# A change to a kernel

A Trainium2 kernel in Tile. Each change is traced through the code before it is run; then its result is given, and at the end why.

## The inputs

From the reference program:

~~~python
D_MODEL = 1024
BATCH = 1
SEQ = 256
DEPTH = 2
N_MIXERS = 4
HEAD_DIM = 64
Q_BLOCK = 128
D_FF = 2816
EPS = 1e-6
NEG = -1e30
FORCE = 1e9
NSA_HQ = 16
NSA_HKV = 4
CMP_BLOCK = 32
CMP_STRIDE = 16
CMP_HIDDEN = 256
SEL_BLOCK = 64
SEL_TOPK = 16
NSA_WINDOW = 512
NSA_IN = NSA_HQ * HEAD_DIM + 6 * NSA_HKV * HEAD_DIM + 3 * NSA_HQ
DIFF_H = 8
DIFF_IN = 3 * DIFF_H * 2 * HEAD_DIM
GDN_H = 8
GDN_DK = 128
GDN_DV = 128
GDN_CONV = 4
GDN_CHUNK = 64
GDN_QKV = GDN_H * (2 * GDN_DK + GDN_DV)
GDN_IN = GDN_QKV + 2 * GDN_H + GDN_H * GDN_DV
SWA_HQ = 16
SWA_HKV = 4
SWA_WINDOW = 128
SWA_IN = (SWA_HQ + 2 * SWA_HKV) * HEAD_DIM
kernel_name = "hybrid_nsa_diff_gdn_swa_macaron"
f32 = jnp.float32
~~~

The reference program's inputs, by name, type and shape:

~~~text
x: float32 [1, 256, 1024]
ffn1_norm: float32 [2, 1024]
ffn1_w_in: float32 [2, 1024, 5632]
ffn1_w_out: float32 [2, 2816, 1024]
mix_norm: float32 [2, 1024]
ffn2_norm: float32 [2, 1024]
ffn2_w_in: float32 [2, 1024, 5632]
ffn2_w_out: float32 [2, 2816, 1024]
nsa_w_in: float32 [1, 1024, 2608]
nsa_w_out: float32 [1, 1024, 1024]
nsa_q_norm: float32 [1, 64]
nsa_k_norm: float32 [1, 3, 64]
nsa_cmp_pos: float32 [1, 2, 32, 64]
nsa_cmp_w1: float32 [1, 2, 2048, 256]
nsa_cmp_w2: float32 [1, 2, 256, 64]
diff_w_in: float32 [1, 1024, 3072]
diff_w_out: float32 [1, 1024, 1024]
diff_q_norm: float32 [1, 64]
diff_k_norm: float32 [1, 64]
diff_lambda: float32 [1, 4, 64]
diff_subln: float32 [1, 128]
gdn_w_in: float32 [0, 1024, 4112]
gdn_w_out: float32 [0, 1024, 1024]
gdn_conv_w: float32 [0, 4, 3072]
gdn_a_log: float32 [0, 8]
gdn_dt_bias: float32 [0, 8]
gdn_o_norm: float32 [0, 128]
swa_w_in: float32 [0, 1024, 1536]
swa_w_out: float32 [0, 1024, 1024]
swa_q_norm: float32 [0, 64]
swa_k_norm: float32 [0, 64]
swa_sinks: float32 [0, 16]
~~~

## The kernel

This version passes the check below.

~~~python
import math
from contextlib import ExitStack
import numpy as np
import concourse.bass as bass
import concourse.tile as tile
from concourse import mybir
from concourse._compat import with_exitstack
F32 = mybir.dt.float32
F32R = mybir.dt.float32r
I32 = mybir.dt.int32
AF = mybir.ActivationFunctionType
ALU = mybir.AluOpType
AX = mybir.AxisListType
P = 128
D = 1024
S = 256
KT = D // P
FF = 2816
NPAIR = FF // 256
EPS = 1e-6
DH = 64
HQ = 16
HKV = 4
NCMP = 16
BIG = 1e35
C_ID = 0
C_DP = 128
C_DC = 384
C_SL = 416
C_HM = 432
C_RV = 440
C_W = 442
def _shape_constants():
    c = np.zeros((P, C_W), np.float32)
    c[:, C_ID:C_ID + P] = np.eye(P)
    t = np.arange(P)[:, None]
    s = np.arange(256)[None, :]
    c[:, C_DP:C_DP + 256] = np.where(s <= t + P, t + P - s, BIG)
    c[:, C_SL:C_SL + HQ] = 2.0 ** (-8.0 * np.arange(1, HQ + 1) / HQ)
    n = np.arange(NCMP)[None, :]
    for tb in range(2):
        dist = (tb * P + t) - (16 * n + 31)
        c[:, C_DC + tb * NCMP:C_DC + (tb + 1) * NCMP] = np.where((dist >= 0) & (n < NCMP - 1), dist, BIG)
        c[:, C_RV + tb] = (tb * P + t[:, 0] >= 31)
    for h in range(8):
        c[h * NCMP:(h + 1) * NCMP, C_HM + h] = 1.0
    return c
class Stream:
    def __init__(self, nc, wp, rb, sb):
        self.nc, self.wp, self.chunks = nc, wp, []
        self.rb, self.ahead = rb, sb - 1
        self.raw, self.split = {}, {}
        self.nl = self.ns = self.i = 0
        self.done = 0
        self.eager = True
        self.pool = 0
    def _load(self):
        i = self.nl
        raw = self.wp["raw"].tile([P, 2048], F32, tag="raw", name=f"raw{i}")
        self.chunks[i][2](raw)
        self.raw[i] = raw
        self.nl += 1
    def _piece(self, step):
        i = self.ns
        _, w, _, split = self.chunks[i]
        raw = self.raw[i]
        if split:
            if self.done == 0:
                self.split[i] = (self.wp["hi"].tile([P, 2048], F32R, tag="hi", name=f"whi{i}"),
                                 self.wp["lo"].tile([P, 2048], F32R, tag="lo", name=f"wlo{i}"))
            hi, lo = self.split[i]
            a, b = self.done, min(w, self.done + step)
            self.nc.scalar.copy(hi[:, a:b], raw[:, a:b])
            m = b - int((b - a) * self.pool) // 64 * 64
            self.nc.vector.tensor_tensor(lo[:, a:m], raw[:, a:m], hi[:, a:m].bitcast(F32), op=ALU.subtract)
            if m < b:
                self.nc.gpsimd.tensor_tensor(lo[:, m:b], raw[:, m:b], hi[:, m:b].bitcast(F32), op=ALU.subtract)
            self.done = b
        else:
            self.split[i] = (raw, None)
            self.done = w
        if self.done == w:
            self.raw.pop(i)
            self.ns += 1
            self.done = 0
        self.loads()
    def loads(self):
        while self.nl < min(len(self.chunks), self.ns + self.rb):
            self._load()
    def pump(self, n=1, step=2048):
        self.loads()
        while n > 0 and self.ns < min(len(self.chunks), self.i + self.ahead):
            self._piece(step)
            n -= 1
    def next(self, key):
        i = self.i
        assert self.chunks[i][0] == key, (self.chunks[i][0], key)
        while self.ns <= i:
            self._piece(2048)
        self.i += 1
        if self.eager:
            self.pump(99)
        return self.split.pop(i)
@with_exitstack
def trunk_kernel(ctx, tc, x, ffn1_norm, ffn1_w_in, ffn1_w_out, mix_norm, ffn2_norm, ffn2_w_in, ffn2_w_out,
                 nsa_w_in, nsa_w_out, nsa_q_norm, nsa_k_norm, nsa_cmp_pos, nsa_cmp_w1, nsa_cmp_w2,
                 diff_w_in, diff_w_out, diff_q_norm, diff_k_norm, diff_lambda, diff_subln, consts, out):
    nc = tc.nc
    pool = lambda name, bufs, **kw: ctx.enter_context(tc.tile_pool(name=name, bufs=bufs, **kw))
    cp = pool("cp", 1)
    xp = pool("xp", 1)
    wp = {k: pool("w" + k, 3) for k in ("raw", "hi", "lo")}
    wk = pool("wk", 2)
    bp = pool("bp", 1)
    tp = pool("tp", 2)
    pp = pool("pp", 1, space=bass.MemoryType.PSUM)
    B = [pp.tile([P, 512], F32, name=f"bank{i}") for i in range(8)]
    uid = [0]
    def nm(s):
        uid[0] += 1
        return f"{s}_{uid[0]}"
    def t8(name, dt=F32):
        return bp.tile([P, 2048], dt, tag="t8", bufs=5, name=nm(name))
    def t2(name, w=512, dt=F32):
        return wk.tile([P, 512], dt, tag="t2", bufs=8, name=nm(name))[:, :w]
    def t3(name, w=768):
        return wk.tile([P, 768], F32, tag="t3", bufs=4, name=nm(name))[:, :w]
    def tiny(name, w):
        return tp.tile([P, 32], F32, tag="tiny", bufs=24, name=nm(name))[:, :w]
    def halves(ap, n):
        return ap.rearrange("p (a b) -> p a b", a=n)
    x_nat = t8("xnat").rearrange("p (b d) -> p b d", b=2)
    xsrc = x[0].rearrange("(b p) d -> p b d", p=P)
    cst = cp.tile([P, C_W], F32, name="cst")
    rows_a = cp.tile([48, P], F32, name="rows_a")
    rows_b = cp.tile([40, P], F32, name="rows_b")
    gcol = cp.tile([P, 96], F32, name="gcol")
    w2sb = cp.tile([P, 2, 2, DH], F32, name="w2sb")
    lam = cp.tile([P, 256], F32, name="lam")
    gk = cp.tile([P, 4], F32, name="gk")
    gsub = cp.tile([P, 1], F32, name="gsub")
    nlam = cp.tile([P, 1], F32, name="nlam")
    POOLN = nc.vector
    lam_init = 0.8 - 0.6 * math.exp(-0.3)
    ident = cst[:, C_ID:C_ID + P]
    dp = cst[:, C_DP:C_DP + 256]
    distc = cst[:, C_DC:C_DC + 32].rearrange("p (b n) -> p b n", b=2)
    slopes = cst[:, C_SL:C_SL + HQ]
    hmask = cst[:, C_HM:C_HM + 8]
    rowv = cst[:, C_RV:C_RV + 2]
    ones = cp.tile([P, 2], F32, name="ones")
    W = Stream(nc, wp, 3, 3)
    def src_cols(key, w, k0, nk, ranges):
        tot = sum(r[1] for r in ranges)
        def fn(raw):
            v = raw[:, :nk * tot].rearrange("p (k f) -> p k f", k=nk)
            o = 0
            for c0, wd in ranges:
                nc.sync.dma_start(v[:, :, o:o + wd],
                                  w[k0 * P:(k0 + nk) * P, c0:c0 + wd].rearrange("(k p) f -> p k f", p=P))
                o += wd
        W.chunks.append((key, nk * tot, fn, True))
    def src_w1(kv, i0):
        def fn(raw):
            v = raw.rearrange("p (i f) -> p i f", i=8)
            for c in range(2):
                r0 = (16 * c + i0) * DH
                nc.sync.dma_start(v[c * DH:(c + 1) * DH],
                                  nsa_cmp_w1[0, kv, r0:r0 + 8 * DH, :].rearrange("(i d) f -> d i f", d=DH))
        W.chunks.append(("w1", 2048, fn, False))
    def plan_ffn(w_in, w_out):
        for p in range(NPAIR):
            for k0 in (0, 4):
                src_cols("in", w_in, k0, 4, [(256 * p, 256), (FF + 256 * p, 256)])
            if p:
                src_cols("out", w_out, 2 * (p - 1), 2, [(0, D)])
        src_cols("out", w_out, 2 * (NPAIR - 1), 2, [(0, D)])
    def plan_proj(key, w, ranges, split):
        k0 = 0
        for nk in split:
            src_cols(key, w, k0, nk, ranges)
            k0 += nk
    def plan_op(w, order):
        for half, hg in order:
            src_cols("op%d%d" % (half, hg), w, 4 * hg, 4, [(512 * half, 512)])
    def first_chunk(raw):
        v = raw.rearrange("p (k c f) -> p k c f", k=4, c=2)
        for k0 in (0, 2):
            for c in range(2):
                nc.sync.dma_start(v[:, k0:k0 + 2, c, :], ffn1_w_in[0, k0 * P:(k0 + 2) * P, c * FF:c * FF + 256].rearrange("(k p) f -> p k f", p=P))
            if k0 == 0:
                nc.sync.dma_start(x_nat[:, :, 512:], xsrc[:, :, 512:])
    plan_ffn(ffn1_w_in[0], ffn1_w_out[0])
    W.chunks[0] = W.chunks[0][:2] + (first_chunk, True)
    wi = nsa_w_in[0]
    plan_proj("kc", wi, [(1024, 512)], (4, 4))
    plan_proj("k", wi, [(1536, 256), (2048, 256)], (4, 4))
    for kv in range(2):
        src_cols("q0", wi, 4 * kv, 4, [(0, 512)])
        src_w1(kv, 0)
        src_w1(kv, 8)
    plan_proj("v", wi, [(1792, 256), (2304, 304)], (3, 3, 2))
    plan_proj("q1", wi, [(512, 512)], (4, 4))
    plan_op(nsa_w_out[0], ((0, 0), (1, 0), (0, 1), (1, 1)))
    plan_ffn(ffn2_w_in[0], ffn2_w_out[0])
    plan_ffn(ffn1_w_in[1], ffn1_w_out[1])
    for key, c0 in (("dk0", 1024), ("dq0", 0), ("dv0", 2048), ("dk1", 1536), ("dq1", 512), ("dv1", 2560)):
        plan_proj(key, diff_w_in[0], [(c0, 512)], (4, 4))
    plan_op(diff_w_out[0], ((0, 0), (1, 0), (0, 1), (1, 1)))
    plan_ffn(ffn2_w_in[1], ffn2_w_out[1])
    nc.sync.dma_start(cst[:, :P], consts[:, :P])
    nc.sync.dma_start(x_nat[:, :, :512], xsrc[:, :, :512])
    nc.scalar.dma_start(rows_a[0:16, :], ffn1_norm.rearrange("l (k p) -> (l k) p", p=P))
    nc.vector.memset(ones, 1.0)
    xT = xp.tile([P, KT, S], F32, name="xT")
    def setup_late():
        for i, g in enumerate((mix_norm, ffn2_norm)):
            nc.sync.dma_start(rows_a[16 + 16 * i:32 + 16 * i, :], g.rearrange("l (k p) -> (l k) p", p=P))
        nc.sync.dma_start(cst[:, P:], consts[:, P:])
        for c in range(2):
            cs = slice(c * DH, (c + 1) * DH)
            nc.sync.dma_start(rows_b[0:1, cs], nsa_q_norm)
            nc.sync.dma_start(rows_b[1:4, cs], nsa_k_norm[0])
            nc.sync.dma_start(rows_b[4:5, cs], diff_q_norm)
            nc.sync.dma_start(rows_b[5:6, cs], diff_k_norm)
            for kv in range(2):
                nc.sync.dma_start(rows_b[8 + 16 * kv:24 + 16 * kv, cs], nsa_cmp_pos[0, kv, 16 * c:16 * c + 16, :])
        nc.sync.dma_start(rows_b[6:7, :], diff_subln)
        nc.sync.dma_start(rows_b[7:8, :], diff_subln)
        nc.sync.dma_start(w2sb, nsa_cmp_w2[0].rearrange("v (c p) d -> p v c d", p=P))
        nc.sync.dma_start(lam, bass.AP(tensor=diff_lambda.tensor, offset=diff_lambda.offset, ap=[[0, P], [1, 256]]))
    def setup_late2(b):
        nc.tensor.transpose(b[:, :48], rows_a, ident[:48, :48])
        nc.vector.tensor_copy(gcol[:, 16:48], b[:, 16:48])
        nc.tensor.transpose(b[:, 64:104], rows_b, ident[:40, :40])
        nc.vector.tensor_copy(gcol[:, 48:88], b[:, 64:104])
        nc.vector.tensor_scalar(gk[:, :3], gcol[:, 49:52], gcol[:, 48:49], -0.125, op0=ALU.mult, op1=ALU.mult)
        nc.vector.tensor_scalar(gk[:, 3:4], gcol[:, 53:54], gcol[:, 52:53], -0.125, op0=ALU.mult, op1=ALU.mult)
        nc.vector.tensor_scalar(gsub, gcol[:, 54:55], 1.0 - lam_init, None, op0=ALU.mult)
    posT = gcol[:, 56:88].rearrange("p (v i) -> p v i", v=2)
    def make_lambda():
        lpr = t2("lpr", 128)
        for c in range(2):
            nc.vector.tensor_tensor(lpr[:, c * DH:(c + 1) * DH], lam[:, 2 * c * DH:(2 * c + 1) * DH],
                                    lam[:, (2 * c + 1) * DH:(2 * c + 2) * DH], op=ALU.mult)
        lsum = tiny("lsum", 2)
        nc.vector.tensor_reduce(lsum, halves(lpr, 2), axis=AX.X, op=ALU.add)
        lexp = tiny("lexp", 2)
        nc.scalar.activation(lexp, lsum, AF.Exp)
        nc.vector.scalar_tensor_tensor(nlam, lexp[:, 1:2], -lam_init, lexp[:, 0:1], op0=ALU.add, op1=ALU.subtract)
    def rsqrt(h, n, out=None, np_=P, eng=None):
        eng = eng or nc.vector
        y, a = out if out is not None else tiny("ry", n)[:np_], tiny("ra", n)[:np_]
        nc.vector.tensor_scalar(a.bitcast(I32), h.bitcast(I32), 1, None, op0=ALU.logical_shift_right)
        nc.vector.tensor_scalar(y.bitcast(I32), a.bitcast(I32), -1, 0x5F3759DF - 0x00400000 + 0x40000000, op0=ALU.mult, op1=ALU.add)
        for _ in range(3):
            eng.tensor_tensor(a, y, y, op=ALU.mult)
            eng.tensor_tensor(a, a, h, op=ALU.mult)
            eng.scalar_tensor_tensor(y, a, 1.5, y, op0=ALU.add, op1=ALU.mult)
        return y
    class Norm:
        def __init__(self, g0):
            self.g0 = g0
            self.hi = xp.tile([P, KT, S], F32R, tag="xhi", name=nm("xhi"))
            self.lo = xp.tile([P, KT, S], F32R, tag="xlo", name=nm("xlo"))
            self.acc = xp.tile([P, 512], F32, tag="acc", bufs=1, name=nm("acc"))
        def bank(self, b, src=None):
            for k in (2 * b, 2 * b + 1):
                g = gcol[:, self.g0 + k:self.g0 + k + 1]
                nc.scalar.activation(self.hi[:, k, :], xT[:, k, :] if src is None else src[:, k - 2 * b], AF.Copy, scale=g)
                nc.vector.scalar_tensor_tensor(self.lo[:, k, :], xT[:, k, :], g, self.hi[:, k, :].bitcast(F32),
                                               op0=ALU.mult, op1=ALU.subtract)
            xb = xT[:, 2 * b:2 * b + 2, :].rearrange("p k t -> p (k t)")
            sq = self.acc if b == 0 else t2("sq")
            if src is None:
                nc.scalar.activation(sq, xb, AF.Square)
            else:
                nc.gpsimd.tensor_tensor(sq, xb, xb, op=ALU.mult)
            if b:
                nc.gpsimd.tensor_tensor(self.acc, self.acc, sq, op=ALU.add)
        def rms(self, ps):
            for tb in range(2):
                for c in range(2):
                    nc.tensor.matmul(ps[:, 2 * tb:2 * tb + 2], self.acc[:, c * S + tb * P:c * S + (tb + 1) * P], ones,
                                     start=(tb == 0 and c == 0), stop=c == 1, skip_group_check=True)
            v = tiny("v", 2)
            nc.vector.tensor_scalar(v, halves(ps[:, 0:4], 2)[:, :, 0], -0.5 / D, -0.5 * EPS, op0=ALU.mult, op1=ALU.add)
            self.r = xp.tile([P, 2], F32, tag="rcol", bufs=2, name=nm("rcol"))
            rsqrt(v, 2, self.r)
        def bcast(self, pb):
            for tb in range(2):
                nc.tensor.matmul(pb[:, tb * P:(tb + 1) * P], self.r[:, tb:tb + 1].to_broadcast([P, P]), ident,
                                 start=tb == 0, stop=True, skip_group_check=True)
            self.rb = xp.tile([P, S], F32, tag="rb", bufs=1, name=nm("rb"))
            nc.vector.tensor_copy(self.rb, pb[:, :S])
    def mm3(ps, wh, wl, xh, xl, start, stop):
        nc.tensor.matmul(ps, wh, xh, start=start, stop=False, skip_group_check=True)
        nc.tensor.matmul(ps, wh, xl, start=False, stop=False, skip_group_check=True)
        nc.tensor.matmul(ps, wl, xh, start=False, stop=stop, skip_group_check=True)
    def residual_bank(b, scale, nxt):
        xb = xT[:, 2 * b:2 * b + 2, :].rearrange("p k t -> p (k t)")
        nc.vector.scalar_tensor_tensor(xb, B[b], scale, xb, op0=ALU.mult, op1=ALU.add)
        nxt.bank(b)
    def ffn(nrm, nxt_g, last=False, first=False):
        hbuf = {}
        xn = None
        def stage1(p):
            gs = [B[4 + 2 * (p % 2)], B[5 + 2 * (p % 2)]]
            for half in range(2):
                hi, lo = W.next("in")
                hv = hi.rearrange("p (k c f) -> p k c f", k=4, c=2)
                lv = lo.rearrange("p (k c f) -> p k c f", k=4, c=2)
                for kk in range(4):
                    k = half * 4 + kk
                    for j in range(2):
                        for c in range(2):
                            mm3(gs[j][:, c * S:(c + 1) * S], hv[:, kk, c, j * P:(j + 1) * P], lv[:, kk, c, j * P:(j + 1) * P],
                                nrm.hi[:, k, :], nrm.lo[:, k, :], k == 0 and c == 0, k == KT - 1)
                    if p == 0 and k == 6:
                        nrm.rms(B[0])
                    if p == 1 and k == 1:
                        nrm.bcast(B[1])
                        evac(0)
        def evac(p):
            gs = [B[4 + 2 * (p % 2)], B[5 + 2 * (p % 2)]]
            hh = halves(t2("hh", 512, F32R), 2)
            hl = halves(t2("hl", 512, F32R), 2)
            ab = [t2("ab"), t2("ab")]
            sh = [t2("sh"), t2("sh")]
            for j in range(2):
                nc.vector.tensor_tensor(halves(ab[j], 2), halves(gs[j], 2), nrm.rb[:, None, :].to_broadcast([P, 2, S]), op=ALU.mult)
            for j in range(2):
                nc.scalar.activation(sh[j][:, :S], ab[j][:, :S], AF.Silu)
            for j in range(2):
                nc.vector.tensor_tensor(sh[j][:, S:], sh[j][:, :S], ab[j][:, S:], op=ALU.mult)
            for j in range(2):
                nc.scalar.copy(hh[:, j, :], sh[j][:, S:])
            for j in range(2):
                nc.vector.tensor_tensor(hl[:, j, :], sh[j][:, S:], hh[:, j, :].bitcast(F32), op=ALU.subtract)
            hbuf[p] = (hh, hl)
        def stage2(p, nxt=None):
            hh, hl = hbuf.pop(p)
            hi, lo = W.next("out")
            hv = hi.rearrange("p (j d) -> p j d", j=2)
            lv = lo.rearrange("p (j d) -> p j d", j=2)
            end = p == NPAIR - 1
            if last:
                for tb in range(2):
                    for ch in range(2):
                        yb = B[2 * tb + ch]
                        for j in range(2):
                            mm3(yb, hh[:, j, tb * P:(tb + 1) * P], hl[:, j, tb * P:(tb + 1) * P],
                                hv[:, j, ch * 512:(ch + 1) * 512], lv[:, j, ch * 512:(ch + 1) * 512],
                                p == 0 and j == 0, end and j == 1)
                        if end:
                            yo = t2("yo")
                            nc.vector.scalar_tensor_tensor(yo, yb, 0.5, xn[:, tb, ch * 512:(ch + 1) * 512],
                                                           op0=ALU.mult, op1=ALU.add)
                            nc.sync.dma_start(out[0, tb * P:(tb + 1) * P, ch * 512:(ch + 1) * 512], yo)
                return
            for d in range(KT):
                for j in range(2):
                    mm3(B[d // 2][:, (d % 2) * S:(d % 2 + 1) * S], hv[:, j, d * P:(d + 1) * P], lv[:, j, d * P:(d + 1) * P],
                        hh[:, j, :], hl[:, j, :], p == 0 and j == 0 and d % 2 == 0, end and j == 1)
                if end and d % 2:
                    residual_bank(d // 2, 0.5, nxt)
        for p in range(NPAIR):
            stage1(p)
            if p:
                evac(p)
            if p == NPAIR - 1 and first:
                setup_late2(B[4 + 2 * ((p + 1) % 2)])
            if p == 0 and last:
                xn = t8("xn").rearrange("p (b d) -> p b d", b=2)
                for tb in range(2):
                    for ch in range(2):
                        pt = B[2 + ch]
                        for kk in range(4):
                            nc.tensor.transpose(pt[:, kk * P:(kk + 1) * P], xT[:, ch * 4 + kk, tb * P:(tb + 1) * P], ident)
                        nc.scalar.copy(xn[:, tb, ch * 512:(ch + 1) * 512], pt)
            if p == 2 and first:
                setup_late()
            if p:
                stage2(p - 1)
        if last:
            stage2(NPAIR - 1)
            return None
        nxt = Norm(nxt_g)
        stage2(NPAIR - 1, nxt)
        return nxt
    def proj(key, nrm, segs, split):
        tot = sum(sg[1] for sg in segs[0])
        k = 0
        for nk in split:
            hi, lo = W.next(key)
            hv = hi[:, :nk * tot].rearrange("p (k f) -> p k f", k=nk)
            lv = lo[:, :nk * tot].rearrange("p (k f) -> p k f", k=nk)
            for kk in range(nk):
                for tb in range(2):
                    o = 0
                    for ps, w, opens in segs[tb]:
                        mm3(ps, nrm.hi[:, k, tb * P:(tb + 1) * P], nrm.lo[:, k, tb * P:(tb + 1) * P],
                            hv[:, kk, o:o + w], lv[:, kk, o:o + w], k == 0 and opens, k == KT - 1)
                        o += w
                yield k
                k += 1
    def full(b):
        return [[(B[b], 512, True)], [(B[b + 1], 512, True)]]
    def qk_norm(b, nrm, r2, outs):
        ss = tiny("ss", 16)
        for tb in range(2):
            sq = t2("qsq")
            nc.scalar.activation(sq, B[b + tb], AF.Square)
            nc.vector.tensor_reduce(ss[:, tb * 8:(tb + 1) * 8], halves(sq, 8), axis=AX.X, op=ALU.add)
        v = tiny("qv", 16)
        for tb in range(2):
            nc.vector.tensor_scalar(v[:, tb * 8:(tb + 1) * 8], ss[:, tb * 8:(tb + 1) * 8], r2[:, tb:tb + 1], -0.5 * EPS,
                                    op0=ALU.mult, op1=ALU.add)
        y = rsqrt(v, 16, eng=POOLN)
        for tb in range(2):
            nc.vector.tensor_scalar(y[:, tb * 8:(tb + 1) * 8], y[:, tb * 8:(tb + 1) * 8], nrm.r[:, tb:tb + 1], None, op0=ALU.mult)
            nc.vector.tensor_tensor(halves(outs[tb], 8), halves(B[b + tb], 8),
                                    y[:, tb * 8:(tb + 1) * 8].unsqueeze(2).to_broadcast([P, 8, DH]), op=ALU.mult)
    def r2_of(nrm):
        r2 = xp.tile([P, 2], F32, tag="r2", bufs=2, name=nm("r2"))
        nc.vector.tensor_tensor(r2, nrm.r, nrm.r, op=ALU.mult)
        nc.vector.tensor_scalar(r2, r2, -0.5 / DH, None, op0=ALU.mult)
        return r2
    def bias_tile(slope):
        b = wk.tile([P, 256], F32, tag="bias", bufs=3, name=nm("bias"))
        nc.gpsimd.tensor_scalar(b, dp, slope, None, op0=ALU.mult)
        return b
    def score_exp(ps, bias, p, mn, sm):
        nc.vector.tensor_tensor_reduce(p, ps, bias, 1.0, 3e38, op0=ALU.add, op1=ALU.min, accum_out=mn)
        nc.scalar.activation(p, p, AF.Exp, bias=mn, scale=-1.0, accum_out=sm)
    def out_proj(half, hg, oh, ol, nxt, scale):
        hi, lo = W.next("op%d%d" % (half, hg))
        hv, lv = halves(hi, 4), halves(lo, 4)
        for jp in range(2):
            for dd in range(4):
                d = half * 4 + dd
                for j in (2 * jp, 2 * jp + 1):
                    mm3(B[d // 2][:, (d % 2) * S:(d % 2 + 1) * S], hv[:, j, dd * P:(dd + 1) * P], lv[:, j, dd * P:(dd + 1) * P],
                        oh[:, 4 * hg + j, :], ol[:, 4 * hg + j, :], hg == 0 and j == 0 and d % 2 == 0, hg == 1 and j == 3)
                if hg == 1 and jp == 1 and d % 2:
                    residual_bank(d // 2, scale, nxt)
                if dd % 2:
                    yield
    def run(gen):
        for _ in gen:
            pass
    class Fill:
        def __init__(self, gen):
            self.gen, self.live = gen, True
        def __call__(self, n=1):
            while self.live and n > 0:
                try:
                    next(self.gen)
                except StopIteration:
                    self.live = False
                n -= 1
    def head_loop(n, qk, chain, tr, pv, fill, counts, mid=None):
        qk(0)
        chain(0)
        if mid:
            mid(0)
        for i in range(n):
            with tc.high_priority(offset=0):
                tr(i)
                if i + 1 < n:
                    qk(i + 1)
                    chain(i + 1)
            W.pump(1, 1024)
            fill(counts[i])
            W.pump(1, 1024)
            with tc.high_priority(offset=0):
                if mid and i + 1 < n:
                    mid(i + 1)
                pv(i)
    NSA_FILL = [2, 2, 2, 2, 2, 2, 2, 1, 2, 2, 2, 2, 2, 2, 1, 1]
    def nsa(nrm, nxt_g):
        for k in proj("kc", nrm, full(4), (4, 4)):
            if k == 5:
                nrm.rms(B[0])
        r = nrm.r
        r2 = r2_of(nrm)
        kcn = t8("kcn").rearrange("p (b h c d) -> p b h c d", b=2, h=8, c=2)
        for tb in range(2):
            nc.scalar.activation(kcn[:, tb], halves(B[4 + tb], 8).unsqueeze(2).to_broadcast([P, 8, 2, DH]), AF.Copy,
                                 scale=r[:, tb:tb + 1])
        kc2 = [bp.tile([P, 16, 65], F32, tag="kc2", bufs=2, name=nm("kc2")) for _ in range(2)]
        for kv in range(2):
            nc.gpsimd.tensor_copy(kc2[kv][:, :, 64], posT[:, kv, :])
            nc.gpsimd.memset(kc2[kv][DH:, :, :64].rearrange("p l (h n) -> p l h n", h=HKV)[:, :, :, 15], 0.0)
        def kc_t(kv, tb):
            pt = B[2 + tb]
            for h in range(HKV):
                nc.tensor.transpose(pt[:, h * P:(h + 1) * P], kcn[:, tb, kv * HKV + h].rearrange("p c d -> p (c d)"), ident)
            dst = kc2[kv][:, :, :64].rearrange("p l (h n) -> p h n l", h=HKV)
            src = pt.rearrange("p (h n l) -> p h n l", h=HKV, l=16)
            nc.scalar.copy(dst[:DH, :, tb * 8:tb * 8 + 8], src[:DH])
            if tb:
                nc.vector.tensor_copy(dst[DH:, :, 7:15], src[DH:])
            else:
                nc.vector.tensor_copy(dst[DH:, :, 0:7], src[DH:, :, 1:8])
        for k in proj("k", nrm, full(6), (4, 4)):
            if k >= 4:
                kc_t((k - 4) // 2, k % 2)
        kn = [t2("kn"), t2("kn")]
        qk_norm(6, nrm, r2, kn)
        kd = t8("kd").rearrange("p (b h c d) -> p b h c d", b=2, h=8, c=2)
        for tb in range(2):
            nc.scalar.copy(kd[:, tb], halves(kn[tb], 8).unsqueeze(2).to_broadcast([P, 8, 2, DH]))
        kTh = t8("kTh", F32R).rearrange("p (h c s) -> p h c s", h=HKV, c=2)
        kTl = t8("kTl", F32R).rearrange("p (h c s) -> p h c s", h=HKV, c=2)
        def k_t(br, tb):
            pt = B[2 + tb]
            for h in range(HKV):
                nc.tensor.transpose(pt[:, h * P:(h + 1) * P], kd[:, tb, br * HKV + h].rearrange("p c d -> p (c d)"), ident)
            dst = kTh[:, :, br, tb * P:(tb + 1) * P]
            nc.scalar.activation(dst, halves(pt, HKV), AF.Copy, scale=gk[:, 1 + br:2 + br])
            nc.vector.scalar_tensor_tensor(kTl[:, :, br, tb * P:(tb + 1) * P], halves(pt, HKV), gk[:, 1 + br:2 + br],
                                           dst.bitcast(F32), op0=ALU.mult, op1=ALU.subtract)
        kcT = bp.tile([P, HKV, 2, NCMP], F32R, tag="kcT", name=nm("kcT"))
        vb = []
        def mlp():
            for kv in range(2):
                for half in range(2):
                    raw, _ = W.next("w1")
                    wv = halves(raw, 8)
                    for c in range(2):
                        for ii in range(8):
                            i = half * 8 + ii
                            nc.tensor.matmul(B[4][:, (kv * 2 + c) * 65:(kv * 2 + c + 1) * 65], wv[:, ii, c * P:(c + 1) * P],
                                             kc2[kv][:, i, :],
                                             start=(kv == 0 and i == 0 and c == 0), stop=i == 15, skip_group_check=True)
                        yield
            hx, hg = t2("hx", 256), t2("hg", 256)
            hb = tiny("hb", 4)
            h65 = B[4][:, :260].rearrange("p (c n) -> p c n", n=65)
            nc.scalar.copy(hb, h65[:, :, 64])
            nc.vector.tensor_tensor(halves(hx, 4), h65[:, :, :64], hb.unsqueeze(2).to_broadcast([P, 4, 64]), op=ALU.add)
            nc.vector.tensor_tensor(hg, hx, hx, op=ALU.mult)
            c0 = math.sqrt(2.0 / math.pi)
            nc.vector.tensor_scalar(hg, hg, c0 * 0.044715, c0, op0=ALU.mult, op1=ALU.add)
            nc.vector.tensor_tensor(hg, hg, hx, op=ALU.mult)
            nc.scalar.activation(hg, hg, AF.Tanh)
            nc.vector.tensor_scalar(hg, hg, 1.0, 0.5, op0=ALU.add, op1=ALU.mult)
            nc.vector.tensor_tensor(hx, hx, hg, op=ALU.mult)
            yield
            pc = B[4][:, 320:448]
            for kv in range(2):
                for c in range(2):
                    nc.tensor.matmul(pc[:DH, kv * DH:(kv + 1) * DH], hx[:, (kv * 2 + c) * DH:(kv * 2 + c + 1) * DH],
                                     w2sb[:, kv, c, :], start=c == 0, stop=c == 1, skip_group_check=True)
            cc, ck = t2("cc", 192), t2("ck", 128)
            nc.vector.tensor_copy(cc[:DH, :P], pc[:DH])
            css = tiny("css", 1)[:DH]
            nc.scalar.activation(cc[:DH, P:], cc[:DH, :DH], AF.Square, accum_out=css)
            cv = tiny("cv", 1)[:DH]
            nc.vector.tensor_scalar(cv, css, -0.5 / DH, -0.5 * EPS, op0=ALU.mult, op1=ALU.add)
            cr = rsqrt(cv, 1, np_=DH, eng=POOLN)
            for c in range(2):
                nc.vector.tensor_scalar(ck[:DH, c * DH:(c + 1) * DH], cc[:DH, :DH], cr[:, 0:1], None, op0=ALU.mult)
            yield
            rr = t2("rr", 256)
            for g in range(2):
                for a in range(2):
                    c0 = (2 * g + a) * NCMP
                    nc.gpsimd.tensor_copy(halves(rr[:DH, g * P + a * DH:g * P + (a + 1) * DH], 4),
                                          ident[:DH, c0:c0 + NCMP].unsqueeze(1).to_broadcast([DH, 4, NCMP]))
            pk = B[5]
            nc.tensor.transpose(pk[:, :DH], ck[:DH], ident[:DH, :DH])
            for g in range(2):
                nc.tensor.matmul(pk[:, (1 + g) * DH:(2 + g) * DH], rr[:DH, g * P:(g + 1) * P], cc[:DH, DH:P],
                                 start=True, stop=True, skip_group_check=True)
            kv_ = halves(pk[:, :DH], HKV)
            nc.scalar.activation(kcT[:, :, 0, :], kv_, AF.Copy, scale=gk[:, 0:1])
            nc.vector.scalar_tensor_tensor(kcT[:, :, 1, :], kv_, gk[:, 0:1], kcT[:, :, 0, :].bitcast(F32),
                                           op0=ALU.mult, op1=ALU.subtract)
            vt_ = bp.tile([P, 2, 8, DH], F32, tag="kc2", bufs=2, name=nm("vb"))
            vb.extend(vt_[:, g] for g in range(2))
            for g in range(2):
                nc.vector.tensor_tensor(vb[g], pk[:, (1 + g) * DH:(2 + g) * DH].unsqueeze(1).to_broadcast([P, 8, DH]),
                                        hmask.unsqueeze(2).to_broadcast([P, 8, DH]), op=ALU.mult)
            yield
        m = mlp()
        for k in proj("q0", nrm, full(0), (4, 4)):
            next(m)
            if k >= 4:
                k_t((k - 4) // 2, k % 2)
        def q_norm(b, dst):
            qn = [t2("qn"), t2("qn")]
            qk_norm(b, nrm, r2, qn)
            qhl = dst.rearrange("p (b h c d) -> p b h c d", b=2, h=8, c=2)
            for tb in range(2):
                t = qhl[:, tb]
                nc.scalar.copy(t[:, :, 0, :], halves(qn[tb], 8))
                nc.vector.tensor_tensor(t[:, :, 1, :], halves(qn[tb], 8), t[:, :, 0, :].bitcast(F32), op=ALU.subtract)
            return qhl
        qT = bp.tile([P, HQ, S], F32R, tag="qT", bufs=1, name=nm("qT"))
        def q_t(qhl, g, tb, hh, pt):
            for h in range(4):
                nc.tensor.transpose(pt[:, h * P:(h + 1) * P],
                                    qhl[:, tb, hh * 4 + h].rearrange("p c d -> p (c d)").bitcast(F32), ident)
            h0 = g * 8 + hh * 4
            (nc.scalar.copy if hh else nc.vector.tensor_copy)(qT[:, h0:h0 + 4, tb * P:(tb + 1) * P], halves(pt, 4))
        qhl0 = q_norm(0, t8("qhl", F32R))
        vsegs = [[(B[2][:, 0:256], 256, True), (B[3][:, 0:304], 304, True)],
                 [(B[2][:, 256:512], 256, False), (B[7][:, 0:304], 304, True)]]
        for k in proj("v", nrm, vsegs, (3, 3, 2)):
            if k in (0, 2, 4):
                next(m)
            if k >= 4:
                j = k - 4
                q_t(qhl0, 0, j % 2, j // 2, B[(6, 0, 1, 6)[j]])
        vn = bp.tile([P, 2, 512], F32, tag="vn", name=nm("vn"))
        gate = bp.tile([P, 2, 48], F32, tag="gate", name=nm("gate"))
        nr = tiny("nr", 2)
        nc.vector.tensor_scalar(nr, r, -1.0, None, op0=ALU.mult)
        for tb in range(2):
            nc.scalar.activation(gate[:, tb, :], B[3 + 4 * tb][:, 256:304], AF.Exp, scale=nr[:, tb:tb + 1])
        for tb in range(2):
            nc.scalar.activation(vn[:, tb, 0:256], B[2][:, tb * 256:(tb + 1) * 256], AF.Copy, scale=r[:, tb:tb + 1])
            nc.scalar.activation(vn[:, tb, 256:512], B[3 + 4 * tb][:, 0:256], AF.Copy, scale=r[:, tb:tb + 1])
        gv = gate.rearrange("p b (h c) -> p b h c", c=3)
        fcg = bp.tile([P, 2, HQ], F32, tag="fcg", name=nm("fcg"))
        o = t8("o").rearrange("p (b f) -> p b f", b=2)
        oh = t8("oh", F32R).rearrange("p (k t) -> p k t", k=KT)
        ol = t8("ol", F32R).rearrange("p (k t) -> p k t", k=KT)
        oc_ = []
        def gates():
            nc.vector.tensor_scalar(gate, gate, 1.0, None, op0=ALU.add)
            nc.vector.reciprocal(gate, gate)
            for tb in range(2):
                nc.vector.tensor_scalar(fcg[:, tb, :], gv[:, tb, :, 0], rowv[:, tb:tb + 1], None, op0=ALU.mult)
        def cmp_group(g):
            pes, fs = [], []
            hs = slice(8 * g, 8 * g + 8)
            for tb in range(2):
                for h in range(8):
                    nc.tensor.matmul(B[tb][:, h * 32:(h + 1) * 32], qT[:, 8 * g + h, tb * P:(tb + 1) * P],
                                     kcT[:, 2 * g + h // 4].rearrange("p c n -> p (c n)"), start=True, stop=True, skip_group_check=True)
            yield
            for tb in range(2):
                pv_ = B[tb][:, :256].rearrange("p (h c n) -> p h c n", h=8, c=2)
                sc = t2("csc", 128)
                sv = halves(sc, 8)
                nc.gpsimd.tensor_tensor(sv, distc[:, tb, None, :].to_broadcast([P, 8, NCMP]),
                                        slopes[:, hs].unsqueeze(2).to_broadcast([P, 8, NCMP]), op=ALU.mult)
                nc.vector.tensor_tensor(sv, pv_[:, :, 0, :], sv, op=ALU.add)
                nc.vector.tensor_tensor(sv, pv_[:, :, 1, :], sv, op=ALU.add)
                mn = tiny("cmn", 8)
                nc.vector.tensor_reduce(mn, sv, axis=AX.X, op=ALU.min)
                nc.vector.tensor_tensor(sv, mn.unsqueeze(2).to_broadcast([P, 8, NCMP]), sv, op=ALU.subtract)
                pe = t2("cpe", 128)
                nc.scalar.activation(pe, sc, AF.Exp)
                sm = tiny("csm", 8)
                nc.vector.tensor_reduce(sm, halves(pe, 8), axis=AX.X, op=ALU.add)
                f = tiny("cf", 8)
                nc.vector.reciprocal(f, sm)
                nc.vector.tensor_tensor(f, f, fcg[:, tb, hs], op=ALU.mult)
                pes.append(pe)
                fs.append(f)
                yield
            for tb in range(2):
                nc.tensor.transpose(B[tb][:, 256:384], pes[tb], ident)
                pcT = t2("pcT", 128)
                nc.scalar.copy(pcT, B[tb][:, 256:384])
                pes[tb] = pcT
            yield
            for tb in range(2):
                nc.tensor.matmul(B[tb], pes[tb], vb[g].rearrange("p h d -> p (h d)"), start=True, stop=True)
                nc.vector.tensor_tensor(halves(oc_[0][:, tb, g * 512:(g + 1) * 512], 8), halves(B[tb], 8),
                                        fs[tb].unsqueeze(2).to_broadcast([P, 8, DH]), op=ALU.mult)
                yield
        def o_add(hp):
            cs = slice(hp * P, (hp + 1) * P)
            nc.gpsimd.tensor_tensor(o[:, :, cs], o[:, :, cs], oc_[0][:, :, cs], op=ALU.add)
        def o_pair(hp, pt):
            cs = slice(hp * P, (hp + 1) * P)
            for tb in range(2):
                nc.tensor.transpose(pt[:, tb * P:(tb + 1) * P], o[:, tb, cs], ident)
            nc.scalar.copy(oh[:, hp, :], pt[:, :S])
            nc.vector.tensor_tensor(ol[:, hp, :], pt[:, :S], oh[:, hp, :].bitcast(F32), op=ALU.subtract)
        def filler():
            gates()
            for _ in proj("q1", nrm, full(0), (4, 4)):
                yield
            oc_.append(xp.tile([P, 2048], F32, tag="xhi", name=nm("oc")).rearrange("p (b f) -> p b f", b=2))
            qhl1 = q_norm(0, xp.tile([P, 2048], F32R, tag="xlo", name=nm("qhl")))
            for n, _ in enumerate(cmp_group(0)):
                yield
                if n >= 3:
                    for j in ((n - 3) * 2, (n - 3) * 2 + 1):
                        if j < 4:
                            q_t(qhl1, 1, j % 2, j // 2, B[2 + j % 2])
            for n, _ in enumerate(cmp_group(1)):
                yield
                if n == 3:
                    for hp in range(4):
                        o_add(hp)
            for hp in range(4):
                o_pair(hp, B[2])
                yield
            yield from out_proj(0, 0, oh, ol, None, 1.0)
        st = {}
        biases = [bias_tile(2.0 ** (-(i + 1) / 2.0)) for i in range(2)]
        def qk(i):
            kvh = i // 4
            for n, kk in enumerate((kTh, kTl)):
                nc.tensor.matmul(halves(B[4][:, :256], 2), qT[:, i, 0:P], kk[:, kvh, :, 0:P], start=n == 0, stop=n == 1)
            for n, kk in enumerate((kTh, kTl)):
                nc.tensor.matmul(halves(B[5], 2), qT[:, i, P:S], kk[:, kvh], start=n == 0, stop=n == 1)
            st[i] = dict(bias=biases.pop(0))
            if i + 2 < HQ:
                biases.append(bias_tile(2.0 ** (-(i + 3) / 2.0)))
        def chain(i):
            d = st[i]
            p = d["p"] = t3("p")
            mn, sm = tiny("mn", 4), tiny("sm", 4)
            d["sm"] = sm
            for br in range(2):
                sl = slice(br * P, (br + 1) * P)
                score_exp(B[4][:, sl], d["bias"][:, P:], p[:, sl], mn[:, br:br + 1], sm[:, br:br + 1])
            for br in range(2):
                sl = slice(256 + br * 256, 512 + br * 256)
                score_exp(B[5][:, br * 256:(br + 1) * 256], d["bias"], p[:, sl], mn[:, 2 + br:3 + br], sm[:, 2 + br:3 + br])
        def tr(i):
            p = st[i]["p"]
            a, b = B[6], B[(7, 3)[i % 2]]
            for c in range(4):
                nc.tensor.transpose(a[:, c * P:(c + 1) * P], p[:, 256 + c * P:256 + (c + 1) * P], ident)
            for c in range(2):
                nc.tensor.transpose(b[:, c * P:(c + 1) * P], p[:, c * P:(c + 1) * P], ident)
            pT = st[i]["pT"] = t3("pT")
            nc.scalar.copy(pT[:, 256:], a)
            nc.vector.tensor_copy(pT[:, :256], b[:, :256])
        def pv(i):
            d = st.pop(i)
            pT, sm = d["pT"], d["sm"]
            kvh = i // 4
            b = B[(7, 3)[i % 2]][:, 256:]
            for br in range(2):
                v0 = br * 256 + kvh * DH
                nc.tensor.matmul(b[:, br * DH:(br + 1) * DH], pT[:, br * P:(br + 1) * P], vn[:, 0, v0:v0 + DH], start=True, stop=True,
                                 skip_group_check=True)
                for sb in range(2):
                    c = 256 + br * 256 + sb * P
                    nc.tensor.matmul(b[:, P + br * DH:P + (br + 1) * DH], pT[:, c:c + P], vn[:, sb, v0:v0 + DH],
                                     start=sb == 0, stop=sb == 1, skip_group_check=True)
            f = tiny("f", 4)
            nc.vector.reciprocal(f, sm)
            nc.vector.tensor_tensor(halves(f, 2), halves(f, 2), gv[:, :, i, 1:3], op=ALU.mult)
            tmp = t2("ot", 256)
            nc.vector.tensor_tensor(halves(tmp, 4), halves(b, 4), f.unsqueeze(2).to_broadcast([P, 4, DH]), op=ALU.mult)
            tv = tmp.rearrange("p (b c d) -> p b c d", b=2, c=2)
            nc.gpsimd.tensor_tensor(o[:, :, i * DH:(i + 1) * DH], tv[:, :, 0], tv[:, :, 1], op=ALU.add)
        fill = Fill(filler())
        W.eager = False
        W.pool = 0.5
        head_loop(HQ, qk, chain, tr, pv, fill, NSA_FILL)
        W.eager = True
        W.pool = 0.25
        fill(1000)
        for hp in range(4, 8):
            o_add(hp)
            o_pair(hp, B[4 + hp % 4])
        run(out_proj(1, 0, oh, ol, None, 1.0))
        nxt = Norm(nxt_g)
        run(out_proj(0, 1, oh, ol, nxt, 1.0))
        run(out_proj(1, 1, oh, ol, nxt, 1.0))
        return nxt
    def diff(nrm, nxt_g):
        vt = t8("v").rearrange("p (b f) -> p b f", b=2)
        kT = t8("kT").rearrange("p (h t) -> p h t", h=8)
        qT = t8("qT").rearrange("p (h t) -> p h t", h=8)
        oh = t8("oh", F32R).rearrange("p (k t) -> p k t", k=KT)
        ol = t8("ol", F32R).rearrange("p (k t) -> p k t", k=KT)
        def k_t(n, g, tb, pt):
            for c in range(4):
                nc.tensor.transpose(pt[:, c * P:(c + 1) * P], n[tb][:, c * P:(c + 1) * P], ident)
            nc.scalar.activation(kT[:, g * 4:g * 4 + 4, tb * P:(tb + 1) * P], halves(pt, 4), AF.Copy, scale=gk[:, 3:4])
        def q_t(n, g, tb, pt):
            for c in range(4):
                nc.tensor.transpose(pt[:, c * P:(c + 1) * P], n[tb][:, c * P:(c + 1) * P], ident)
            nc.scalar.copy(qT[:, g * 4:g * 4 + 4, tb * P:(tb + 1) * P], halves(pt, 4))
        def v_ev(g, b):
            for tb in range(2):
                nc.scalar.activation(vt[:, tb, g * 512:(g + 1) * 512], B[b + tb], AF.Copy, scale=nrm.r[:, tb:tb + 1])
        def normed(b, name):
            n = [t2(name), t2(name)]
            qk_norm(b, nrm, r2, n)
            return n
        for k in proj("dk0", nrm, full(4), (4, 4)):
            if k == 5:
                nrm.rms(B[0])
            if k == 6:
                make_lambda()
        r2 = r2_of(nrm)
        kn = normed(4, "kn")
        for k in proj("dq0", nrm, full(6), (4, 4)):
            if k >= 6:
                k_t(kn, 0, k - 6, B[2 + k - 6])
        qn = normed(6, "qn")
        for tb in range(2):
            q_t(qn, 0, tb, B[4 + tb])
        ob = {}
        def sub_a(j):
            b = B[7]
            raw = ob[j] = t2("oraw")
            nc.vector.tensor_copy(raw, b)
        def sub_b(j, pt):
            raw = ob.pop(j)
            sq = t2("dsq")
            nc.scalar.activation(sq, raw, AF.Square)
            ss = tiny("dss", 4)
            nc.vector.tensor_reduce(ss, halves(sq, 4), axis=AX.X, op=ALU.add)
            v = tiny("dv", 4)
            nc.vector.tensor_scalar(v, ss, -0.5 / P, -0.5 * EPS, op0=ALU.mult, op1=ALU.add)
            y = rsqrt(v, 4, eng=POOLN)
            on = t2("on")
            nc.vector.tensor_tensor(halves(on, 4), halves(raw, 4), y.unsqueeze(2).to_broadcast([P, 4, P]), op=ALU.mult)
            yield
            for c in range(4):
                nc.tensor.transpose(pt[:, c * P:(c + 1) * P], on[:, c * P:(c + 1) * P], ident)
            dst = oh[:, 2 * j:2 * j + 2, :].rearrange("p h t -> p (h t)")
            nc.scalar.activation(dst, pt, AF.Copy, scale=gsub[:, 0:1])
            nc.vector.scalar_tensor_tensor(ol[:, 2 * j:2 * j + 2, :].rearrange("p h t -> p (h t)"), pt, gsub[:, 0:1],
                                           dst.bitcast(F32), op0=ALU.mult, op1=ALU.subtract)
            yield
        def filler():
            for k in proj("dv0", nrm, full(0), (4, 4)):
                yield
            v_ev(0, 0)
            for _ in proj("dk1", nrm, full(2), (4, 4)):
                yield
            kn = normed(2, "kn")
            for k in proj("dq1", nrm, full(0), (4, 4)):
                if k >= 6:
                    k_t(kn, 1, k - 6, B[2 + k - 6])
                yield
            qn = normed(0, "qn")
            for k in proj("dv1", nrm, full(2), (4, 4)):
                if k in (2, 3):
                    q_t(qn, 1, k - 2, B[k - 2])
                yield
            v_ev(1, 2)
            for j in range(2):
                yield from sub_b(j, B[2 + j])
            yield from out_proj(0, 0, oh, ol, None, 1.0)
            yield from sub_b(2, B[2])
            yield from out_proj(1, 0, oh, ol, None, 1.0)
        st = {}
        biases = [bias_tile(2.0 ** (-(h + 1))) for h in range(2)]
        def qk(h):
            bias = biases.pop(0)
            if h + 2 < 8:
                biases.append(bias_tile(2.0 ** (-(h + 3))))
            for c in range(2):
                pr = slice(c * DH, (c + 1) * DH)
                nc.tensor.matmul(B[4 + c][:, :P], qT[pr, h, 0:P], kT[pr, h, 0:P], start=True, stop=True, skip_group_check=True)
                nc.tensor.matmul(B[4 + c][:, P:P + S], qT[pr, h, P:S], kT[pr, h, :], start=True, stop=True, skip_group_check=True)
            st[h] = dict(bias=bias)
        def chain(h):
            d = st[h]
            p = d["p"] = t3("p")
            mn, sm = tiny("mn", 4), tiny("sm", 4)
            d["sm"] = sm
            for c in range(2):
                sl = slice(c * P, (c + 1) * P)
                score_exp(B[4 + c][:, :P], d["bias"][:, P:], p[:, sl], mn[:, c:c + 1], sm[:, c:c + 1])
                sl = slice(256 + c * 256, 512 + c * 256)
                score_exp(B[4 + c][:, P:P + S], d["bias"], p[:, sl], mn[:, 2 + c:3 + c], sm[:, 2 + c:3 + c])
        def mid(h):
            d = st[h]
            p = d["p"]
            f = tiny("f", 4)
            nc.vector.reciprocal(f, d["sm"])
            fv = halves(f, 2)
            nc.vector.tensor_scalar(fv[:, :, 1], fv[:, :, 1], nlam[:, 0:1], None, op0=ALU.mult)
            for tb in range(2):
                o0, w = (0, P) if tb == 0 else (256, S)
                nc.vector.tensor_scalar(p[:, o0 + w:o0 + 2 * w], p[:, o0 + w:o0 + 2 * w], f[:, 2 * tb + 1:2 * tb + 2], None,
                                        op0=ALU.mult)
                nc.vector.scalar_tensor_tensor(p[:, o0:o0 + w], p[:, o0:o0 + w], f[:, 2 * tb:2 * tb + 1],
                                               p[:, o0 + w:o0 + 2 * w], op0=ALU.mult, op1=ALU.add)
        def tr(h):
            p = st[h]["p"]
            for i, c in enumerate((0, 256, 256 + P)):
                nc.tensor.transpose(B[6][:, i * P:(i + 1) * P], p[:, c:c + P], ident)
            aT = st[h]["aT"] = t2("aT", 384)
            nc.scalar.copy(aT, B[6][:, :384])
        def pv(h):
            aT = st.pop(h)["aT"]
            vs = slice(h * P, (h + 1) * P)
            a = (h % 2) * 256
            nc.tensor.matmul(B[7][:, a:a + P], aT[:, :P], vt[:, 0, vs], start=True, stop=True, skip_group_check=True)
            for sb in range(2):
                nc.tensor.matmul(B[7][:, a + P:a + 2 * P], aT[:, (1 + sb) * P:(2 + sb) * P], vt[:, sb, vs],
                                 start=sb == 0, stop=sb == 1, skip_group_check=True)
            if h % 2:
                sub_a(h // 2)
        fill = Fill(filler())
        W.eager = False
        W.pool = 0.5
        head_loop(8, qk, chain, tr, pv, fill, [9,8,11,5,2,3,3,1], mid)
        W.eager = True
        W.pool = 0.25
        s3 = sub_b(3, B[4])
        next(s3)
        fill(1000)
        run(s3)
        nxt = Norm(nxt_g)
        run(out_proj(0, 1, oh, ol, nxt, 1.0))
        run(out_proj(1, 1, oh, ol, nxt, 1.0))
        return nxt
    W.loads()
    nc.tensor.transpose(B[4][:, :16], rows_a[:16, :], ident[:16, :16])
    nc.vector.tensor_copy(gcol[:, :16], B[4][:, :16])
    nrm = Norm(0)
    for b in range(4):
        for kk in range(2):
            for tb in range(2):
                nc.tensor.transpose(B[b][:, kk * S + tb * P:kk * S + (tb + 1) * P],
                                    x_nat[:, tb, (2 * b + kk) * P:(2 * b + kk + 1) * P], ident)
        nc.vector.tensor_copy(xT[:, 2 * b:2 * b + 2, :].rearrange("p k t -> p (k t)"), B[b])
        nrm.bank(b, halves(B[b], 2))
        if b < 2:
            W.pump(2, 512)
    W.pump(99, 512)
    nrm = ffn(nrm, 16, first=True)
    W.pool = 0.25
    nrm = nsa(nrm, 32)
    W.pool = 0
    nrm = ffn(nrm, 8)
    nrm = ffn(nrm, 24)
    W.pool = 0.25
    nrm = diff(nrm, 40)
    W.pool = 0
    ffn(nrm, None, last=True)
_INS = ["x", "ffn1_norm", "ffn1_w_in", "ffn1_w_out", "mix_norm", "ffn2_norm", "ffn2_w_in", "ffn2_w_out",
        "nsa_w_in", "nsa_w_out", "nsa_q_norm", "nsa_k_norm", "nsa_cmp_pos", "nsa_cmp_w1", "nsa_cmp_w2",
        "diff_w_in", "diff_w_out", "diff_q_norm", "diff_k_norm", "diff_lambda", "diff_subln"]
_OUTS = [((1, S, D), "float32")]
def kernel(**inputs):
    import concourse.bacc as _bacc
    from concourse.bass_utils import run_bass_kernel_spmd as _run
    nc = _bacc.Bacc("TRN2", target_bir_lowering=False, num_devices=1)
    arrays, args = {}, []
    data = {name: np.ascontiguousarray(inputs[name]) for name in _INS}
    data["consts"] = _shape_constants()
    for name, a in data.items():
        arrays[f"in_{name}_dram"] = a
        args.append(nc.dram_tensor(f"in_{name}_dram", a.shape, mybir.dt.from_np(a.dtype), kind="ExternalInput").ap())
    for i, (shape, dtype) in enumerate(_OUTS):
        args.append(nc.dram_tensor(f"out_{i}_dram", shape, mybir.dt.from_np(np.dtype(dtype)), kind="ExternalOutput").ap())
    with tile.TileContext(nc) as tc:
        trunk_kernel(tc, *args)
    r = _run(nc, [arrays], core_ids=[0])
    return r.results[0]["out_0_dram"]
~~~

## The check

Each version is built for the chip and then run in the instruction-level simulator with its race detector on. The run must end, and the outputs must be finite and agree with the reference within bounds. A version can fail by a data race, a semaphore race, a deadlock, NaN or inf, wrong values, a read of memory that it has not written, or a refusal by the build. The simulator fills memory that was never written with NaN and refuses most reads of bytes that still belong to an earlier tile. Tile gives a tile its slot at its first write; tiles of one tag take their slots in the order in which the code first writes them, while other ready work may be reordered; a deadlock over slots is found when the kernel is built.

## Change 1, to the kernel above

~~~diff
--- before.py
+++ after.py
@@ -904,7 +904,7 @@
         fill = Fill(filler())
         W.eager = False
         W.pool = 0.5
-        head_loop(8, qk, chain, tr, pv, fill, [9,8,11,5,2,3,3,1], mid)
+        head_loop(8, qk, chain, tr, pv, fill, [9,8,12,4,2,2,3,2], mid)
         W.eager = True
         W.pool = 0.25
         s3 = sub_b(3, B[4])
~~~

### Trace

1. The diff has one hunk, in `diff`. The list passed to `head_loop` as `counts` goes from `[9,8,11,5,2,3,3,1]` to `[9,8,12,4,2,2,3,2]`. It sets how many `next` calls `fill` makes on `filler()` in each trip. No shape, index, tag or bank name changes. What moves is the place of filler pieces relative to `tr`, `qk`, `chain`, `mid` and `pv`, and so the order of PE work, `t2`/`tiny` first writes and `W.next`/`W.pump` calls.

2. The filler's resumptions, numbered:
   - 1-8 are dv0.
   - 9 is `v_ev(0, 0)` plus dk1 k=0, and 10-16 the rest of dk1.
   - 17 is `normed(2, "kn")` plus dq1 k=0. 18-24 are the rest of dq1, with `k_t` in 23 and 24.
   - 25 is `normed(0, "qn")` plus dv1 k=0. 26-32 are the rest of dv1, with `q_t` in 27 and 28.
   - 33 is `v_ev(1, 2)` and the first part of `sub_b(0)`, 34 its second part.
   - 35-36 are `sub_b(1)`, 37-40 `out_proj(0, 0)` (2 jp x 2 yields), 41-42 `sub_b(2)`, 43-46 `out_proj(1, 0)`.

3. Running totals after each trip: old 9,17,28,33,35,38,41,42; new 9,17,29,33,35,37,40,42. Trips 0, 1, 3, 4 and 7 end at the same place. Trip 2 ends one later, trips 5 and 6 one earlier.

4. Is head 4 scored before its keys and queries exist? In trip 3, `qk(i + 1)` reads `qT[pr, 4, ...]` and `kT[pr, 4, ...]` before that trip's fill. The new total after trip 2 is 29, past 28 (the last `q_t`) and 24 (the last `k_t`). Both halves are written first.

5. Is V present for each `pv`? `pv(0)` comes after resumption 9, which runs `v_ev(0, 0)` for heads 0-3. `pv(4)` reads `vt` columns 512 on, written by `v_ev(1, 2)` in 33, reached by the end of trip 3.

6. Can `ob.pop(j)` precede its `sub_a`? `pv(1)`, `pv(3)`, `pv(5)`, `pv(7)` store entries 0..3, each after its trip's fill. Resumption 33 falls in trip 3, after `pv(1)`. Resumption 35 falls in trip 4, after `pv(3)`. Resumption 41 now falls in trip 7 instead of 6, and `pv(5)` was in trip 5. Entry 3 is popped only by `s3`, after the loop. Every key exists.

7. Do the moved pieces meet the head loop in a bank? The moved resumptions are 29 (dv1 k=4, B[2]/B[3]), 38 and 41. Resumption 38 is `out_proj(0, 0)` with d=2,3, so B[1]; 41 touches no PSUM. The head loop uses B[4] to B[7]. Filler order within itself is fixed by the generator: `v_ev` drains B[2]/B[3] before `sub_b(0)` transposes into B[2], and out_proj's B[0]/B[1] accumulation has no `start=True` from other work between its pieces. `sub_b(2)` writes B[2], not B[0]/B[1].

8. Can `t2` with 8 slots block? In the late trips the first writes now run: oraw2 (`pv(5)`), aT6, aT7, dsq2, on2, oraw3, then dsq3, on3. oraw2 now lives through `pv(6)` and `tr(7)`. Before oraw3 the live tiles are at most oraw2, aT7, dsq2 and on2: four of eight. on2 is freed by the transposes of resumption 42, before `pv(7)` in the code. Nothing there waits on a later first write.

9. `tiny` has 24 slots. Trip 7 adds dss, dv, ry, ra for `sub_b(2)`, while head 7's mn, sm and f were already consumed by `chain(7)` and `mid(7)` in trip 6. A handful are live. The five `t8` tiles are untouched.

10. Weight stream: does shifting `W.next` against `W.pump` overrun three `hi`/`lo` slots? `pump` stops at `self.ns < min(len(self.chunks), self.i + self.ahead)` with ahead 2, so the chunk in use plus two are held. Resumption 29 now calls dv1's second `next` in trip 2, ahead of trip 2's second pump. `next` finishes partial pieces by `while self.ns <= i`, starting from `self.done`, so no columns are skipped. Splitting chunk i+2 reuses the slot of i-1, whose matmuls are already emitted. Key order is unchanged, so the assert holds.

11. After the loop the total is 42 as before: `s3` starts on B[4], then `fill(1000)` runs 43-46, which read `oh` columns 0-3, complete since 36.

12. The riskiest access is head 4's `qk` reading `qT`/`kT` in trip 3; the total of 29 after trip 2 closes it. Nothing found breaks, and the arithmetic is identical. The forecast is a pass.

Verdict before the run: it passes the check (chance of passing: 96 in 100).

### Result

The version passed the check.

## Why change 1 passed

A near version read memory that it had not written, or went out of bounds:

~~~text
RuntimeError: Attempt to read data for sbuf tensor qT_437_8082 (id: 808) accessed memory that's potentially conflicting with
  - kTl_101_2464 (line 123, id: 235)
~~~

From that version to this one:

~~~diff
--- before.py
+++ after.py
@@ -905,5 +905,5 @@
         W.eager = False
         W.pool = 0.5
-        head_loop(8, qk, chain, tr, pv, fill, [9,8,8,8,2,3,4,2], mid)
+        head_loop(8, qk, chain, tr, pv, fill, [9,8,12,4,2,2,3,2], mid)
         W.eager = True
         W.pool = 0.25
~~~

The rule comes from the code. `head_loop` emits `qk(i + 1)` before `fill(counts[i])`, so `qk(4)` in trip 3 sees only what the first three counts resumed. It reads `qT[pr, h, 0:P]` and `kT[pr, h, :]` with h = 4. Those columns are written by the filler's group-1 `k_t` (resumptions 23, 24) and `q_t` (27, 28). Counts 9, 8, 12 total 29, so both halves of `qT` and `kT` stand before the read. The kernel before the change had 28, exactly enough.

The near version had 9, 8, 8, a total of 25. That reaches dv1 k=0, after `k_t` but two resumptions short of `if k in (2, 3): q_t(qn, 1, k - 2, B[k - 2])`. In program order the read of head 4's queries then has no earlier write to depend on. `qT` is a `t8` tile in a shared slot, and the message says the `qT` read touched bytes conflicting with `kTl` from `nsa`, an earlier tile of that tag. The message names no reading instruction; likely it is a matmul of `qk(4)`. It names `qT` and not `kT`, which fits 25 being past 24.

The later counts only move resumptions 38 and 41 one trip later, and neither crosses a value it needs.

The trace in hindsight. The forecast was right. Step 4 decided it: 29 after trip 2 against 28 for the last `q_t` and 24 for the last `k_t`. Recounting the resumptions in step 2 and the totals 9, 17, 29, 33, 35, 37, 40, 42 gives the same numbers. Step 12 picked the access the near version fails on. The pass settles for this build the doubts about `t2` and `tiny` slots (steps 8, 9) and about `W.next` against `W.pump` (step 10); a run on a chip was not run.

To carry over. When the counts that drive a generator between pipelined heads change, number its resumptions and compare the running total before each `qk(i + 1)` with the resumption that last writes the `qT` and `kT` columns it reads. An unchanged grand total says nothing about this.
